# A change to a kernel

A Trainium2 kernel in Tile. Each change is traced through the code before it is run; then its result is given, and at the end why.

## The inputs

From the reference program:

~~~python
D_MODEL = 1024
BATCH = 1
SEQ = 2048
DEPTH = 1
DEC_BATCH = 8
DEC_SEQ = 8
PAST_LEN = 16384
PAGE_SIZE = 128
MIX_WIDTH = D_MODEL
HGRN_WIDTH = MIX_WIDTH // 2
CONV_WIDTH = MIX_WIDTH - HGRN_WIDTH
HGRN_HEAD_DIM = 128
HGRN_HEADS = HGRN_WIDTH // HGRN_HEAD_DIM
CONV_K = 3
D_FF = 4 * D_MODEL
CHUNK = 64
PROJ_WIDTH = 4 * HGRN_WIDTH + 3 * CONV_WIDTH
SPLITS = (HGRN_WIDTH, 2 * HGRN_WIDTH, 3 * HGRN_WIDTH, 4 * HGRN_WIDTH,
          4 * HGRN_WIDTH + CONV_WIDTH, 4 * HGRN_WIDTH + 2 * CONV_WIDTH)
ALPHA = float((2 * DEPTH) ** 0.25)
BETA = float((8 * DEPTH) ** -0.25)
LN_EPS = 1e-5
RMS_EPS = 1e-6
kernel_name = "hgrn2_shortconv_hybrid_step"
_first_inputs = setup_inputs
_narrow_inputs = setup_inputs
~~~

The reference program's inputs, by name, type and shape:

~~~text
x_prompt: float32 [1, 2048, 1024]
x_sample: float32 [8, 8, 1024]
state_hgrn: float32 [1, 8, 4, 128, 128]
state_conv: float32 [1, 8, 2, 512]
w_in: float32 [1, 1024, 3584]
lb_logits: float32 [1, 512]
conv_w: float32 [1, 3, 512]
onorm_g: float32 [1, 512]
w_out: float32 [1, 1024, 1024]
ln1_g: float32 [1, 1024]
ln1_b: float32 [1, 1024]
w_ff1: float32 [1, 1024, 4096]
w_ff2: float32 [1, 4096, 1024]
ln2_g: float32 [1, 1024]
ln2_b: float32 [1, 1024]
~~~

## The kernel

This version passes the check below.

~~~python
from contextlib import ExitStack
import numpy as np
import concourse.bass as bass
import concourse.tile as tile
from concourse import mybir
from concourse._compat import with_exitstack
F32 = mybir.dt.float32
F32R = mybir.dt.float32r
U8 = mybir.dt.uint8
AF = mybir.ActivationFunctionType
ALU = mybir.AluOpType
AX = mybir.AxisListType
P = 128
D = 1024
KT = D // P
SEQ = 2048
TB = 512
NB = SEQ // TB
NC = TB // P
NS = 64
SB = 1
NH = 4
NF = 32
FC = 4
ALPHA = float(2.0 ** 0.25)
LN_EPS = 1e-5
RMS_EPS = 1e-6
SLOT = TB + NS
NSLOT = 45
NCH = NF // FC
M_ORDER = (4, 5, 6, 7, 0, 1, 2, 3)
@with_exitstack
def hybrid_step(ctx, tc, a, o):
    nc = tc.nc
    v, s, g, te = nc.vector, nc.scalar, nc.gpsimd, nc.tensor
    cst = ctx.enter_context(tc.tile_pool(name="cst", bufs=1))
    pool = ctx.enter_context(tc.tile_pool(name="pool", bufs=1))
    psum = ctx.enter_context(tc.tile_pool(name="psum", bufs=8, space=bass.MemoryType.PSUM))
    count = [0]
    def new(shape, tag, bufs, dt=F32):
        count[0] += 1
        return pool.tile(list(shape), dt, tag=tag, bufs=bufs, name=f"{tag}{count[0]}")
    def S(shape=(P, SLOT), dt=F32):
        return new(shape, "S", NSLOT, dt)
    def TOK(dt=F32):
        return new((P, D), "tok", 8, dt)
    def SM(shape):
        return new(shape, "sm", 16)
    def SQ(shape):
        return new(shape, "sq", 10)
    def PS(shape=(P, 512)):
        count[0] += 1
        return psum.tile(list(shape), F32, tag="ps", bufs=8, name=f"ps{count[0]}")
    ident = cst.tile([P, P], F32, name="ident")
    masks = cst.tile([P, 5, NC * 64], U8, name="masks")
    smask = cst.tile([NS, 8], F32, name="smask")
    small = cst.tile([P, 36], F32, name="small")
    lnb = cst.tile([P, 4, D], F32, name="lnb")
    nhalf = cst.tile([P, NH], F32, name="nhalf")
    halo = cst.tile([P, 4, 2], F32, name="halo")
    lw = cst.tile([P, 6, NH], F32, name="lw")
    lbl, onorm, convw = small[:, 0:4], small[:, 4:8], small[:, 8:20]
    lngt, lnbt = small[:, 20:28], small[:, 28:36]
    lb, omlb = lw[:, 4, :], lw[:, 5, :]
    mask_f = S((P, 5, 64))
    def load_constants():
        nc.sync.dma_start(small, a["small"])
        nc.sync.dma_start(ident, a["ident"])
        nc.sync.dma_start(mask_f, a["masks"])
        nc.sync.dma_start(smask, a["smask"])
        g.memset(nhalf, -0.5)
        g.memset(halo, 0.0)
    def constants():
        v.tensor_reduce(lw[:, 0, :], lbl.unsqueeze(2), axis=AX.X, op=ALU.max)
        v.tensor_tensor(lw[:, 1, :], lbl, lw[:, 0, :], ALU.subtract)
        s.activation(lw[:, 2, :], lw[:, 1, :], AF.Exp)
        v.tensor_reduce(lw[:, 3, :], lw[:, 2, :].unsqueeze(2), axis=AX.X, op=ALU.add)
        v.reciprocal(lw[:, 0, :], lw[:, 3, :])
        v.tensor_tensor(lw[:, 1, :], lw[:, 2, :], lw[:, 0, :], ALU.mult)
        v.tensor_tensor(lb, lw[:, 1, :], lw[:, 1, :], ALU.subtract)
        v.tensor_scalar(omlb, lb, -1.0, 1.0, ALU.mult, ALU.add)
        v.tensor_copy(masks.rearrange("p l (c t) -> p l c t", c=NC),
                      mask_f.unsqueeze(2).to_broadcast([P, 5, NC, 64]))
    later = []
    def flush():
        while later:
            later.pop(0)()
    def split(hi, lo, src):
        s.activation(hi, src, AF.Copy)
        later.append(lambda: v.tensor_tensor(lo, src, hi.bitcast(F32), ALU.subtract))
    units, handles, stages = [], {}, {}
    at = {"dma": 0, "split": 0}
    def add_unit(src, scale=None, cols=D, use=None, spare=False):
        units.append((src, scale, cols, use, spare))
        return len(units) - 1
    def unit_dma():
        src, _, cols, _, _ = units[at["dma"]]
        st = TOK() if at["dma"] < 6 else new((P, D), "st", 3)
        nc.sync.dma_start(st[:, :cols], src)
        stages[at["dma"]] = st
        at["dma"] += 1
    def unit_split():
        i = at["split"]
        at["split"] += 1
        _, scale, _, use, spare = units[i]
        st = stages.pop(i)
        if use is not None:
            use(st)
            return
        wh = new((P, D), "wh", 4, F32R)
        if scale is None:
            s.activation(wh, st, AF.Copy)
        else:
            s.activation(wh, st, AF.Identity, scale=scale)
        def low():
            wl = TOK(F32R) if spare else new((P, D), "wl", 4, F32R)
            if scale is None:
                v.tensor_tensor(wl, st, wh.bitcast(F32), ALU.subtract)
            else:
                v.scalar_tensor_tensor(wl, st, scale, wh.bitcast(F32), ALU.mult, ALU.subtract)
            handles[i] = (wh, wl)
        later.append(low)
    def ahead(i):
        flush()
        while at["split"] < min(len(units), i):
            flush()
            if at["dma"] < min(len(units), at["split"] + 3):
                unit_dma()
            unit_split()
    def weights(i, kept=0):
        ahead(i + 4 - kept)
        return handles.pop(i)
    bg = []
    def pump():
        if bg:
            bg.pop(0)()
    def mm3(out, lh, ll, rh, rl, first, last):
        te.matmul(out, lh, rh, start=first, stop=False)
        te.matmul(out, lh, rl, start=False, stop=False)
        te.matmul(out, ll, rh, start=False, stop=last)
    def mm_pair(out, pair, rh, rl, first, last):
        te.matmul(out, pair, rh, start=first, stop=False)
        te.matmul(out, pair, rl, start=False, stop=last)
    def upper(bank):
        tmp = S((P, 512))
        s.activation(tmp[:NS], bank[NS:2 * NS, :], AF.Copy)
        return tmp[:NS]
    def ln_half(st, z, n, i):
        v.bn_stats(st[:n, 6 * i:6 * i + 6], z[:n, 512 * i:512 * i + 512])
    def ln_rstd(st, n):
        v.bn_aggr(st[:n, 12:14], st[:n, 0:12])
        v.tensor_scalar(st[:n, 14:15], st[:n, 13:14], LN_EPS, None, ALU.add)
        g.tensor_tensor(st[:n, 15:16], st[:n, 14:15], nhalf[:n, 0:1], ALU.pow)
    def ln_stats(z, n):
        st = SM((P, 17))
        for i in range(2):
            ln_half(st, z, n, i)
        ln_rstd(st, n)
        return st
    def layer_norm2(z, n, dst):
        st = [None]
        def a1():
            st[0] = ln_stats(z, n)
        def a2():
            v.scalar_tensor_tensor(z[:n], z[:n], st[0][:n, 12:13], lnb[:n, 2, :], ALU.subtract, ALU.mult)
        def a3():
            v.scalar_tensor_tensor(z[:n], z[:n], st[0][:n, 15:16], lnb[:n, 3, :], ALU.mult, ALU.add)
            nc.gpsimd.dma_start(dst, z[:n, :])
        return [a1, a2, a3]
    xt = [([], []) for _ in range(NB)]
    xpair = []
    plan = []
    def x_units(b):
        def use(st):
            for j in range(2):
                hi, lo = S((P, SLOT), F32R), S((P, SLOT), F32R)
                xt[b][0].append(hi)
                xt[b][1].append(lo)
                split(hi[:, 0:TB], lo[:, 0:TB], st[:, j * TB:(j + 1) * TB])
        def use_s(st):
            xpair.append(TOK(F32R))
            xp = xpair[0].rearrange("p (k t) -> p k t", t=P)
            split(xp[:, :, 0:NS], xp[:, :, NS:P], st[:, 0:KT * NS].rearrange("p (k t) -> p k t", t=NS))
            for k in range(KT):
                split(xt[b][0][k][:, TB:TB + NS], xt[b][1][k][:, TB:TB + NS], st[:, k * NS:(k + 1) * NS])
        return [(a["xt"][b, u], D, use) for u in range(4)] + ([(a["xst"], KT * NS, use_s)] if b == SB else [])
    def w_in(i):
        return add_unit(a["w_in"][i])
    for b in range(NB):
        pl = {}
        pl["m1"] = [w_in(0)]
        if b == 0:
            for src, cols, use in x_units(0):
                add_unit(src, cols=cols, use=use)
        pl["m1"] += [w_in(i) for i in (4, 1, 5, 2, 6, 3, 7)]
        pl["m2"] = [w_in(20 + i) for i in range(8)]
        pl["m3"] = [[w_in(8 + 3 * ct + j) for j in range(3)] for ct in range(4)]
        pl["tiles"] = [[0, 1], [2, 3, 4] if b == SB else [2, 3]]
        pl["m4"] = [[(m, add_unit(a["w_out"][m], scale=onorm[:, m:m + 1] if m < 4 else None)) for m in ms]
                    for ms in (M_ORDER, M_ORDER[:-2])]
        pl["nf"] = nf = 2 * FC + (2 if b == SB else 0)
        pl["f0"] = [[(f, add_unit(a["w_ff1"][f])) for f in range(n)] for n in (nf, nf - 2)]
        pl["ff"] = []
        nx = x_units(b + 1) if b + 1 < NB else []
        for c in range(NCH):
            row = []
            for k in range(4):
                u2 = add_unit(a["w_ff2"][c * 4 + k], spare=b == NB - 1 and c == NCH - 1 and k == 3)
                f = (c + 1) * FC + k
                u1 = add_unit(a["w_ff1"][f]) if nf <= f < NF else None
                if c >= NCH - 2 and nx:
                    src, cols, use = nx.pop(0)
                    add_unit(src, cols=cols, use=use)
                row.append((u2, u1))
            pl["ff"].append(row)
        for src, cols, use in nx:
            add_unit(src, cols=cols, use=use)
        plan.append(pl)
    for _ in range(6):
        unit_dma()
    load_constants()
    carry = None
    for b in range(NB):
        pl = plan[b]
        samp = b == SB
        ncols = TB + (NS if samp else 0)
        segs = [(0, 512)] if not samp else [(0, 256), (256, 320)]
        nt = NC + (1 if samp else 0)
        tsz = [P] * NC + ([NS] if samp else [])
        tcol = [c * P for c in range(nt)]
        if b == 0:
            while at["split"] < 7:
                if at["split"] >= 6:
                    unit_dma()
                unit_split()
                flush()
            constants()
        xh, xl = xt[b]
        qs, ks, fs, scs, kds = {}, {}, {}, {}, {}
        tot7 = SM((P, NH, NC))
        tot3 = SM((P, NH, 8)) if samp else None
        sscs, skds = {}, {}
        vg = {}
        gates, ready = [], []
        cath, catl = {}, {}
        def ptile(u):
            wh, wl = weights(u)
            banks = [PS() for _ in segs]
            for k in range(KT):
                for (c0, n), ps in zip(segs, banks):
                    mm3(ps[:, :n], wh[:, k * P:(k + 1) * P], wl[:, k * P:(k + 1) * P],
                        xh[k][:, c0:c0 + n], xl[k][:, c0:c0 + n], k == 0, k == KT - 1)
                if k == 3:
                    yield
            return banks
        def m1():
            for i in range(8):
                h, isf = i // 2, i % 2
                banks = yield from ptile(pl["m1"][i])
                if not isf:
                    q, sg = S(), S()
                    for (c0, n), ps in zip(segs, banks):
                        s.activation(sg[:, c0:c0 + n], ps[:, :n], AF.Sigmoid)
                    def silu(h=h, q=q, sg=sg, banks=banks):
                        for (c0, n), ps in zip(segs, banks):
                            v.tensor_tensor(q[:, c0:c0 + n], ps[:, :n], sg[:, c0:c0 + n], ALU.mult)
                        qs[h] = q
                    later.append(silu)
                else:
                    sp, sn = S(), S()
                    for (c0, n), ps in zip(segs, banks):
                        s.activation(sp[:, c0:c0 + n], ps[:, :n], AF.Sigmoid)
                        s.activation(sn[:, c0:c0 + n], ps[:, :n], AF.Sigmoid, scale=-1.0)
                    s.activation(sp[:, :ncols], sp[:, :ncols], AF.Identity, scale=omlb[:, h:h + 1],
                                 bias=lb[:, h:h + 1])
                    s.activation(sn[:, :ncols], sn[:, :ncols], AF.Copy, scale=omlb[:, h:h + 1])
                    fs[h], ks[h] = sp, sn
                    later.append(lambda h=h: ready.append(h))
                if b == 0 and i >= 4:
                    nc.sync.dma_start(lnb[:, i - 4, :], a["lnb"][:, i - 4, :])
                yield
        def m2():
            for part in range(2):
                banks = [PS() for _ in range(nt)]
                for u in range(4):
                    wh, wl = weights(pl["m2"][part * 4 + u])
                    for j in range(2):
                        k = 2 * u + j
                        for t in range(nt):
                            n = tsz[t]
                            cs = slice(tcol[t], tcol[t] + n)
                            rh, rl = wh[:, j * 512:(j + 1) * 512], wl[:, j * 512:(j + 1) * 512]
                            if t == NC:
                                mm_pair(banks[t], xpair[0][:, k * P:(k + 1) * P], rh, rl, k == 0, k == KT - 1)
                            else:
                                mm3(banks[t], xh[k][:, cs], xl[k][:, cs], rh, rl, k == 0, k == KT - 1)
                        yield
                for t in range(nt):
                    n = tsz[t]
                    if part == 0:
                        vg[t] = TOK()
                    z = vg[t][:n, part * 512:part * 512 + 512]
                    if t == NC:
                        up = upper(banks[t])
                        def gate_s(z=z, up=up, ps=banks[t], part=part):
                            if part == 0:
                                v.tensor_tensor(z, ps[:NS, :], up, ALU.add)
                                return
                            v.tensor_tensor(up, ps[:NS, :], up, ALU.add)
                            s.activation(z, up, AF.Sigmoid)
                            v.tensor_tensor(z, up, z, ALU.mult)
                            gates.append(True)
                        later.append(gate_s)
                    elif part == 0:
                        s.activation(vg[t][:n, 0:512], banks[t][:n, :], AF.Copy)
                    else:
                        s.activation(vg[t][:n, 512:1024], banks[t][:n, :], AF.Sigmoid)
                        def gate(z=vg[t][:n, 512:1024], ps=banks[t][:n, :]):
                            v.tensor_tensor(z, ps, z, ALU.mult)
                            gates.append(True)
                        later.append(gate)
            xpair.clear()
        ych, ycl = [], []
        ycp = S((P, 4, P), F32R) if samp else None
        def m3():
            for ct in range(4):
                w0, w1, w2 = (convw[:, ct * 3 + j:ct * 3 + j + 1] for j in range(3))
                banks = yield from ptile(pl["m3"][ct][0])
                cc = S()
                for (c0, n), ps in zip(segs, banks):
                    s.activation(cc[:, c0:c0 + n], ps[:, :n], AF.Copy)
                yield
                banks = yield from ptile(pl["m3"][ct][1])
                u = S()
                us = None
                v.tensor_copy(u[:, 0:2], halo[:, ct, :])
                for (c0, n), ps in zip(segs, banks):
                    m = min(n, TB - c0)
                    v.tensor_tensor(u[:, 2 + c0:2 + c0 + m], ps[:, :m], cc[:, c0:c0 + m], ALU.mult)
                    if m < n:
                        us = SQ((P, 8, 10))
                        nc.gpsimd.dma_start(us[:, :, 0:2], a["cbuf"][ct])
                        v.tensor_tensor(us[:, :, 2:10], ps[:, m:n].rearrange("p (b t) -> p b t", t=8),
                                        cc[:, TB:TB + NS].rearrange("p (b t) -> p b t", t=8), ALU.mult)
                v.tensor_copy(halo[:, ct, :], u[:, TB:TB + 2])
                t = S()
                s.activation(t[:, 0:TB], u[:, 0:TB], AF.Copy, scale=w0)
                def taps(t=t, u=u, us=us, w0=w0, w1=w1, w2=w2, ct=ct):
                    v.scalar_tensor_tensor(t[:, 0:TB], u[:, 1:1 + TB], w1, t[:, 0:TB], ALU.mult, ALU.add)
                    v.scalar_tensor_tensor(t[:, 0:TB], u[:, 2:2 + TB], w2, t[:, 0:TB], ALU.mult, ALU.add)
                    if samp:
                        ts_ = t[:, TB:TB + NS].rearrange("p (b t) -> p b t", t=8)
                        v.tensor_scalar(ts_, us[:, :, 0:8], w0, None, ALU.mult)
                        v.scalar_tensor_tensor(ts_, us[:, :, 1:9], w1, ts_, ALU.mult, ALU.add)
                        v.scalar_tensor_tensor(ts_, us[:, :, 2:10], w2, ts_, ALU.mult, ALU.add)
                        nc.gpsimd.dma_start(o["cs"][ct], us[:, :, 8:10])
                later.append(taps)
                yield
                banks = yield from ptile(pl["m3"][ct][2])
                for (c0, n), ps in zip(segs, banks):
                    v.tensor_tensor(t[:, c0:c0 + n], ps[:, :n], t[:, c0:c0 + n], ALU.mult)
                hi, lo = S((P, SLOT), F32R), S((P, SLOT), F32R)
                split(hi[:, :TB], lo[:, :TB], t[:, :TB])
                if samp:
                    split(ycp[:, ct, 0:NS], ycp[:, ct, NS:P], t[:, TB:ncols])
                ych.append(hi)
                ycl.append(lo)
                yield
            if b == NB - 1:
                nc.gpsimd.dma_start(o["cp"], halo)
        def head(h):
            q, k, f = qs[h], ks[h], fs[h]
            q3 = q[:, :TB].rearrange("p (c t) -> p c t", t=P)
            k3 = k[:, :TB].rearrange("p (c t) -> p c t", t=P)
            sc = S((P, NC, P))
            scs[h] = sc
            sch = sc.rearrange("p c t -> p (c t)")
            if samp:
                ssc = SQ((P, NS))
                sscs[h] = ssc
            tt = S()
            cur, off, end = f, 0, 0
            for lev in range(-1, 7):
                ps = PS((P, NC, P))
                L = 1 << max(lev, 0)
                for c in range(NC):
                    for x, y, w in (((0, 0, P),), ((0, 32, 32), (64, 96, 32)), ((0, 64, 64),))[max(lev - 4, 0)]:
                        te.matmul(ps[x:x + w, c, y:y + w], k3[:, c, x:x + w], q3[:, c, y:y + w], start=True, stop=True)
                if samp and lev < 3:
                    ps2 = PS()
                    te.matmul(ps2[:NS, :NS], k[:, TB:TB + NS], q[:, TB:TB + NS], start=True, stop=True)
                if lev < 0:
                    v.tensor_tensor(sc, ps, ident.unsqueeze(1).to_broadcast([P, NC, P]), ALU.mult)
                    if samp:
                        v.tensor_tensor(ssc[:NS, :], ps2[:NS, :NS], ident[:NS, :NS], ALU.mult)
                    v.tensor_tensor(q[:, :ncols], q[:, :ncols], f[:, :ncols], ALU.mult)
                    yield
                    continue
                if lev > 4:
                    for x in range(0, P, 2 * L):
                        v.tensor_copy(sc[x:x + L, :, x + L:x + 2 * L], ps[x:x + L, :, x + L:x + 2 * L])
                else:
                    v.copy_predicated(
                        sch.rearrange("p (j r l) -> p j r l", r=2, l=L)[:, :, 1, :],
                        masks[:, lev, :].rearrange("p (j l) -> p j l", l=L),
                        ps.rearrange("p c t -> p (c t)").rearrange("p (j r l) -> p j r l", r=2, l=L)[:, :, 1, :],
                    )
                if samp and lev < 3:
                    v.copy_predicated(
                        ssc[:NS, :].rearrange("p (j r l) -> p j r l", r=2, l=L)[:, :, 1, :],
                        masks[:NS, lev, 0:NS // 2].rearrange("p (j l) -> p j l", l=L),
                        ps2[:NS, :NS].rearrange("p (j r l) -> p j r l", r=2, l=L)[:, :, 1, :],
                    )
                cols = ncols if lev < 3 else TB
                n2 = cols // (2 * L)
                tv = cur[:, off:off + 2 * n2].rearrange("p (j r) -> p j r", r=2)
                qv = q[:, :cols].rearrange("p (j r l) -> p j r l", r=2, l=L)
                kv = k[:, :cols].rearrange("p (j r l) -> p j r l", r=2, l=L)
                v.tensor_tensor(qv[:, :, 1, :], qv[:, :, 1, :], tv[:, :, 0:1].to_broadcast([P, n2, L]), ALU.mult)
                v.tensor_tensor(kv[:, :, 0, :], kv[:, :, 0, :], tv[:, :, 1:2].to_broadcast([P, n2, L]), ALU.mult)
                if lev == 6:
                    v.tensor_tensor(tot7[:, h, :], tv[:, :, 0], tv[:, :, 1], ALU.mult)
                else:
                    noff = end
                    end = noff + n2
                    v.tensor_tensor(tt[:, noff:noff + n2], tv[:, :, 0], tv[:, :, 1], ALU.mult)
                    cur, off = tt, noff
                    if samp and lev == 2:
                        v.tensor_copy(tot3[:, h, :], tt[:, noff + TB // 8:noff + TB // 8 + 8])
                yield
            ps = PS((P, NC, P))
            for c in range(NC):
                te.transpose(ps[:, c, :], k3[:, c, :], ident)
            kd = S((P, NC, P))
            s.activation(kd, ps, AF.Copy)
            kds[h] = kd
            if samp:
                ps2 = PS()
                te.transpose(ps2[:NS, :P], k[:, TB:TB + NS], ident)
                skd = SQ((P, P))
                s.activation(skd[:NS, :], ps2[:NS, :P], AF.Copy)
                skds[h] = skd
            yield
        def out_stages(c, pso, n):
            ms = SM((P, 12))
            og = S((P, NH, P))
            for h in range(NH):
                s.activation(og[:n, h, :], pso[:n, h, :], AF.Square, scale=float(P ** -0.5),
                             accum_out=ms[:n, h:h + 1])
            yield
            v.tensor_scalar(ms[:n, 4:8], ms[:n, 0:4], RMS_EPS, None, ALU.add)
            g.tensor_tensor(ms[:n, 8:12], ms[:n, 4:8], nhalf[:n, :], ALU.pow)
            yield
            for h in range(NH):
                s.activation(og[:n, h, :], pso[:n, h, :], AF.Copy, scale=ms[:n, 8 + h:9 + h])
            yield
            v.tensor_tensor(og[:n], og[:n], vg.pop(c)[:n, 512:1024].rearrange("p (h d) -> p h d", d=P), ALU.mult)
            yield
            pst = PS((P, NH, P))
            for h in range(NH):
                te.transpose(pst[:, h, :n], og[:n, h, :], ident[:n, :n])
            if c == NC:
                cath[c] = hi = S((P, NH, P), F32R)
                split(hi[:, :, 0:NS], hi[:, :, NS:P], pst[:, :, :n])
            else:
                cath[c], catl[c] = S((P, NH, P), F32R), S((P, NH, P), F32R)
                split(cath[c], catl[c], pst)
            yield
        def chunks():
            nonlocal carry
            while len(kds) < NH or len(vg) < nt:
                yield
            sts = [carry]
            for c in range(NC):
                psu = PS((P, NH, P))
                for h in range(NH):
                    te.matmul(psu[:, h, :], kds[h][:, c, :], vg[c][:, h * P:(h + 1) * P], start=True, stop=True)
                st, old = S((P, NH, P)), sts[-1]
                if old is None:
                    v.tensor_copy(st, psu)
                else:
                    for h in range(NH):
                        v.scalar_tensor_tensor(st[:, h, :], old[:, h, :], tot7[:, h, c:c + 1], psu[:, h, :],
                                               ALU.mult, ALU.add)
                sts.append(st)
                yield
            kds.clear()
            carry = sts[NC]
            if b == NB - 1:
                nc.gpsimd.dma_start(o["hp"].rearrange("h k v -> k h v"), carry)
            while len(gates) < nt:
                yield
            live = []
            c = 0
            smp = sample() if samp else None
            while c < NC or live or smp:
                for gen in list(live):
                    if next(gen, 0) == 0:
                        live.remove(gen)
                if c < NC:
                    pso = PS((P, NH, P))
                    old = sts[c]
                    for h in range(NH):
                        te.matmul(pso[:, h, :], scs[h][:, c, :], vg[c][:, h * P:(h + 1) * P], start=True,
                                  stop=old is None)
                        if old is not None:
                            te.matmul(pso[:, h, :], qs[h][:, c * P:(c + 1) * P], old[:, h, :], start=False, stop=True)
                    sts[c] = None
                    gen = out_stages(c, pso, P)
                    next(gen)
                    live.append(gen)
                    c += 1
                elif smp:
                    r = next(smp, 0)
                    if r == 0:
                        smp = None
                    elif r is not None:
                        gen = out_stages(NC, r, NS)
                        next(gen)
                        live.append(gen)
                yield
        def sample():
            vs = vg[NC]
            pso = PS((P, NH, P))
            s0s = {}
            def load(h):
                s0s[h] = [S((P, 4, P)), S((P, 4, P))]
                for i in range(2):
                    nc.sync.dma_start(s0s[h][i], a["s0"][4 * i:4 * i + 4, h].rearrange("b k d -> k b d"))
            load(0)
            load(1)
            qmask = S((P, 8, NS))
            nc.sync.dma_start(qmask, a["qmask"])
            yield
            for h in range(NH):
                s0 = s0s.pop(h)
                vm = [S((P, 4, P)), S((P, 4, P))]
                for i in range(2):
                    v.tensor_tensor(vm[i][:NS], vs[:NS, h * P:(h + 1) * P].unsqueeze(1).to_broadcast([NS, 4, P]),
                                    smask[:, 4 * i:4 * i + 4].unsqueeze(2).to_broadcast([NS, 4, P]), ALU.mult)
                qm = S((P, 8, NS))
                v.tensor_tensor(qm, qs[h][:, TB:TB + NS].unsqueeze(1).to_broadcast([P, 8, NS]), qmask, ALU.mult)
                yield
                te.matmul(pso[:NS, h, :], sscs[h][:NS, :], vs[:NS, h * P:(h + 1) * P], start=True, stop=False)
                for bb in range(8):
                    te.matmul(pso[:NS, h, :], qm[:, bb, :], s0[bb // 4][:, bb % 4, :], start=False, stop=bb == 7)
                for i in range(2):
                    psu = PS((P, 4, P))
                    te.matmul(psu.rearrange("p b d -> p (b d)"), skds[h][:NS, :],
                              vm[i][:NS].rearrange("p b d -> p (b d)"), start=True, stop=True)
                    v.tensor_tensor(s0[i], s0[i], tot3[:, h, 4 * i:4 * i + 4].unsqueeze(2).to_broadcast([P, 4, P]),
                                    ALU.mult)
                    v.tensor_tensor(s0[i], s0[i], psu, ALU.add)
                    nc.gpsimd.dma_start(o["hs"][4 * i:4 * i + 4, h].rearrange("b k d -> k b d"), s0[i])
                if h + 2 < NH:
                    load(h + 2)
                yield
            yield pso
        def recur():
            live, nxt = [], 0
            while live or nxt < NH:
                if nxt < NH and nxt in ready:
                    live.append(head(nxt))
                    nxt += 1
                if len(live) < 2:
                    yield
                for gen in list(live):
                    if next(gen, 0) == 0:
                        live.remove(gen)
                    else:
                        yield
            yield from chunks()
        rec = recur()
        rec_done = False
        def rec_step():
            nonlocal rec_done
            if not rec_done:
                rec_done = next(rec, 0) == 0
        def main():
            yield from m1()
            yield from m2()
            yield from m3()
        for i, _ in enumerate(main()):
            rec_step()
            if i >= 16 and i % (2 if samp else 4) == 0:
                rec_step()
            pump()
        while bg:
            pump()
        xt[b] = None
        xh = xl = None
        x1 = {}
        x1h = [S((P, SLOT), F32R) for _ in range(KT)]
        x1l = [S((P, SLOT), F32R) for _ in range(KT)]
        def norm_steps(tl):
            steps = [([], []) for _ in range(8)]
            sts, tmps = {}, {}
            def stats(t):
                sts[t] = ln_stats(x1[t], tsz[t])
            def scale(t):
                st, n = sts[t], tsz[t]
                v.scalar_tensor_tensor(st[:n, 16:17], st[:n, 12:13], -1.0, st[:n, 15:16], ALU.mult, ALU.mult)
                s.activation(x1[t][:n, :], x1[t][:n, :], AF.Identity, scale=st[:n, 15:16], bias=st[:n, 16:17])
            def flip(t, i):
                n = tsz[t]
                ps = PS((P, 4, P))
                for j in range(4):
                    k = 4 * i + j
                    te.transpose(ps[:, j, :n], x1[t][:n, k * P:(k + 1) * P], ident[:n, :n])
                tmp = tmps[t, i] = S((P, 4, P))
                if i == 0:
                    for j in range(4):
                        k = 4 * i + j
                        s.activation(tmp[:, j, :n], ps[:, j, :n], AF.Identity, scale=lngt[:, k:k + 1],
                                     bias=lnbt[:, k:k + 1])
                else:
                    gt, bt = (x[:, 4 * i:4 * i + 4].unsqueeze(2).to_broadcast([P, 4, n]) for x in (lngt, lnbt))
                    v.tensor_tensor(tmp[:, :, :n], ps[:, :, :n], gt, ALU.mult)
                    v.tensor_tensor(tmp[:, :, :n], tmp[:, :, :n], bt, ALU.add)
            def part(t, i):
                tmp = tmps.pop((t, i))
                for j in range(4):
                    k = 4 * i + j
                    cs = slice(tcol[t], tcol[t] + tsz[t])
                    split(x1h[k][:, cs], x1l[k][:, cs], tmp[:, j, :tsz[t]])
            at_ = 2
            for i, t in enumerate(tl):
                steps[i][0].append(lambda t=t: stats(t))
                steps[i + 1][0].append(lambda t=t: scale(t))
                for k in range(2):
                    steps[at_][1].append(lambda t=t, k=k: flip(t, k))
                    steps[at_ + 1][0].append(lambda t=t, k=k: part(t, k))
                    at_ += 1 if tsz[t] == P else k
            return steps
        lnq = []
        def before():
            if lnq:
                for f in lnq[0][0]:
                    f()
        def after():
            if lnq:
                for f in lnq.pop(0)[1]:
                    f()
        def drain():
            while lnq:
                before()
                after()
        def affine(t, dh):
            z = x1[t][:tsz[t], dh * 512:dh * 512 + 512]
            for i, op in enumerate((ALU.mult, ALU.add)):
                v.tensor_tensor(z, z, lnb[:tsz[t], i, dh * 512:dh * 512 + 512], op)
        def add_sum(z, bank, t, scaled):
            up = upper(bank) if t == NC else None
            if scaled:
                v.scalar_tensor_tensor(z, z, ALPHA, bank[:tsz[t], :], ALU.mult, ALU.add)
            else:
                v.tensor_tensor(z, z, bank[:tsz[t], :], ALU.add)
            if up is not None:
                v.tensor_tensor(z, z, up, ALU.add)
        held = []
        def twice(passes, i):
            us = passes[i]
            if i == 1:
                yield held.pop()
                ahead(us[2][1] + 1)
                yield held.pop()
            for j, (x, u) in enumerate(us):
                w = weights(u, 1 if i == 0 and j == len(us) - 1 else 0)
                if i == 0 and j >= len(us) - 2:
                    held.append((x, w))
                yield x, w
        for ps_i, tl in enumerate(pl["tiles"]):
            for t in tl:
                n = tsz[t]
                x1[t] = TOK()
                src = a["x"][b * TB + t * P:b * TB + t * P + n, :] if t < NC else a["xs"]
                nc.sync.dma_start(x1[t][:n, :], src)
            banks = {(t, dh): PS() for t in tl for dh in range(2)}
            for i, (m, (wh, wl)) in enumerate(twice(pl["m4"], ps_i)):
                before()
                if m < 4:
                    while not all(t in cath for t in tl):
                        rec_step()
                    flush()
                for t in tl:
                    cs = slice(tcol[t], tcol[t] + P)
                    for dh in range(2):
                        ds_ = slice(dh * 512, dh * 512 + 512)
                        if t == NC:
                            mm_pair(banks[t, dh], cath[t][:, m, :] if m < 4 else ycp[:, m - 4, :],
                                    wh[:, ds_], wl[:, ds_], i == 0, i == 7)
                        else:
                            lh, ll = ((cath[t][:, m, :], catl[t][:, m, :]) if m < 4
                                      else (ych[m - 4][:, cs], ycl[m - 4][:, cs]))
                            mm3(banks[t, dh], lh, ll, wh[:, ds_], wl[:, ds_], i == 0, i == 7)
                rec_step()
                after()
            for t in tl:
                n = tsz[t]
                for dh in range(2):
                    ds_ = slice(dh * 512, dh * 512 + 512)
                    add_sum(x1[t][:n, ds_], banks[t, dh], t, True)
            drain()
            lnq += norm_steps(tl)
        cath, catl, ych, ycl = {}, {}, [], []
        hid, hidp = {}, {}
        def ff1(f, w, sg):
            wh, wl = w
            before()
            if f not in hid:
                hid[f] = (S((P, SLOT), F32R), S((P, SLOT), F32R))
            hi, lo = hid[f]
            banks = [PS() for _ in sg]
            for k in range(KT):
                for (c0, n), ps in zip(sg, banks):
                    mm3(ps[:, :n], wh[:, k * P:(k + 1) * P], wl[:, k * P:(k + 1) * P],
                        x1h[k][:, c0:c0 + n], x1l[k][:, c0:c0 + n], k == 0, k == KT - 1)
            r = S()
            for (c0, n), ps in zip(sg, banks):
                s.activation(r[:, c0:c0 + n], ps[:, :n], AF.Relu)
            a0, a1 = sg[0][0], sg[-1][0] + sg[-1][1]
            s.activation(r[:, a0:a1], r[:, a0:a1], AF.Square)
            split(hi[:, a0:min(a1, TB)], lo[:, a0:min(a1, TB)], r[:, a0:min(a1, TB)])
            if a1 > TB:
                if f // FC not in hidp:
                    hidp[f // FC] = S((P, FC, P), F32R)
                hp = hidp[f // FC][:, f % FC, :]
                split(hp[:, 0:NS], hp[:, NS:P], r[:, TB:a1])
            after()
        for f, w in twice(pl["f0"], 0):
            ff1(f, w, [(0, 256)])
        drain()
        flush()
        for t in range(nt):
            lnq += [([lambda t=t: affine(t, 0)], []), ([], [])]
        for f, w in twice(pl["f0"], 1):
            ff1(f, w, [(256, ncols - 256)])
        for t in range(nt):
            lnq += [([lambda t=t: affine(t, 1)], [])]
        def accumulate(c, t, dh, bank):
            add_sum(x1[t][:tsz[t], dh * 512:dh * 512 + 512], bank, t, c == 0)
        def ff2(bank, t, f, w, j, first, last):
            hi, lo = hid[f]
            cs = slice(tcol[t], tcol[t] + P)
            rh, rl = (x[:, j * 512:(j + 1) * 512] for x in w)
            if t == NC:
                mm_pair(bank, hidp[f // FC][:, f % FC, :], rh, rl, first, last)
            else:
                mm3(bank, hi[:, cs], lo[:, cs], rh, rl, first, last)
        def dst(t):
            return o["y"][b * TB + t * P:b * TB + t * P + tsz[t], :] if t < NC else o["ys"]
        for c in range(NCH):
            if b == NB - 1 and c == NCH - 1:
                ws = [weights(pl["ff"][c][i][0]) for i in range(4)]
                for t in range(nt):
                    n = tsz[t]
                    st = SM((P, 17))
                    for dh in range(2):
                        bank = PS()
                        for i in range(FC):
                            ff2(bank, t, c * FC + i, ws[dh * 2 + i // 2], i % 2, i == 0, i == FC - 1)
                        accumulate(c, t, dh, bank)
                        ln_half(st, x1[t], n, dh)
                    ln_rstd(st, n)
                    for dh in range(2):
                        ds_ = slice(dh * 512, dh * 512 + 512)
                        z = x1[t][:n, ds_]
                        v.scalar_tensor_tensor(z, z, st[:n, 12:13], lnb[:n, 2, ds_], ALU.subtract, ALU.mult)
                        v.scalar_tensor_tensor(z, z, st[:n, 15:16], lnb[:n, 3, ds_], ALU.mult, ALU.add)
                        nc.sync.dma_start(dst(t)[:, ds_], z)
                break
            for dh in range(2):
                banks = [PS() for _ in range(nt)]
                for u in range(2):
                    u2, u1 = pl["ff"][c][dh * 2 + u]
                    w = weights(u2)
                    for j in range(2):
                        for t in range(nt):
                            ff2(banks[t], t, c * FC + 2 * u + j, w, j, u == 0 and j == 0, u == 1 and j == 1)
                            if c == 0:
                                before()
                                after()
                    if u == 1:
                        for t in range(nt):
                            accumulate(c, t, dh, banks[t])
                    if u1 is not None:
                        ff1((c + 1) * FC + dh * 2 + u, weights(u1), segs)
            for f in range(c * FC, (c + 1) * FC):
                del hid[f]
            hidp.pop(c, None)
        for t in range(nt):
            bg.extend(layer_norm2(x1[t], tsz[t], dst(t)))
        x1 = x1h = x1l = None
def _masks():
    m = np.zeros((P, 5, 64), np.float32)
    for lev in range(5):
        L = 1 << lev
        for i in range(64):
            j = i // L
            m[2 * j * L:(2 * j + 1) * L, lev, i] = 1
    return m
def _layout(i):
    f = {k: np.asarray(x) for k, x in i.items()}
    x = f["x_prompt"][0]
    xs = f["x_sample"].reshape(NS, D)
    out = {}
    out["x"] = x
    out["xs"] = xs
    out["xt"] = x.reshape(NB, TB, 4, 2, P).transpose(0, 2, 4, 3, 1).reshape(NB, 4, P, 2 * TB)
    out["xst"] = xs.reshape(NS, KT, P).transpose(2, 1, 0).reshape(P, KT * NS)
    w = f["w_in"][0]
    def cols(lo, n):
        return w[:, lo:lo + n * P].reshape(KT, P, n, P).transpose(2, 1, 0, 3).reshape(n, P, D)
    q, fg = cols(0, 4), cols(512, 4)
    bb, cc, hh = cols(2048, 4), cols(2560, 4), cols(3072, 4)
    conv = np.stack([cc, hh, bb], 1).reshape(12, P, D)
    tok = w[:, 1024:2048].reshape(4, 2, P, 2, 512).transpose(3, 0, 2, 1, 4).reshape(8, P, D)
    out["w_in"] = np.concatenate([q, fg, conv, tok], 0)
    out["w_out"] = f["w_out"][0].reshape(8, P, D)
    out["w_ff1"] = f["w_ff1"][0].reshape(KT, P, NF, P).transpose(2, 1, 0, 3).reshape(NF, P, D)
    out["w_ff2"] = (f["w_ff2"][0].reshape(NF // FC, 2, 2, P, 2, 512).transpose(0, 4, 1, 3, 2, 5)
                    .reshape(NF // FC * 4, P, D))
    out["s0"] = f["state_hgrn"][0]
    out["cbuf"] = f["state_conv"][0].reshape(8, 2, 4, P).transpose(2, 3, 0, 1)
    out["small"] = np.concatenate([
        f["lb_logits"][0].reshape(4, P).T, f["onorm_g"][0].reshape(4, P).T,
        f["conv_w"][0].reshape(3, 4, P).transpose(2, 1, 0).reshape(P, 12),
        f["ln1_g"][0].reshape(KT, P).T, f["ln1_b"][0].reshape(KT, P).T], 1)
    ln = np.stack([f["ln1_g"][0], f["ln1_b"][0], f["ln2_g"][0], f["ln2_b"][0]], 0)
    out["lnb"] = np.broadcast_to(ln[None], (P, 4, D))
    out["ident"] = np.eye(P, dtype=np.float32)
    out["masks"] = _masks()
    sm = np.zeros((NS, 8), np.float32)
    for t in range(NS):
        sm[t, t // 8] = 1.0
    out["smask"] = sm
    out["qmask"] = np.broadcast_to(sm.T[None], (P, 8, NS))
    return {k: np.ascontiguousarray(x) for k, x in out.items()}
_OUTS = {"y": (SEQ, D), "ys": (NS, D), "hp": (NH, P, P), "cp": (P, 4, 2), "hs": (8, NH, P, P), "cs": (4, P, 8, 2)}
def kernel(**inputs):
    import concourse.bacc as _bacc
    from concourse.bass_utils import run_bass_kernel_spmd as _run
    arrays = _layout(inputs)
    nc = _bacc.Bacc("TRN2", target_bir_lowering=False, num_devices=1)
    a = {k: nc.dram_tensor(f"in_{k}", x.shape, mybir.dt.from_np(x.dtype), kind="ExternalInput").ap()
         for k, x in arrays.items()}
    o = {k: nc.dram_tensor(f"out_{k}", sh, F32, kind="ExternalOutput").ap() for k, sh in _OUTS.items()}
    with tile.TileContext(nc) as tc:
        with tc.manual_schedule():
            hybrid_step(tc, a, o)
    r = _run(nc, [{f"in_{k}": x for k, x in arrays.items()}], core_ids=[0])
    got = {k: np.asarray(r.results[0][f"out_{k}"]) for k in _OUTS}
    return (
        got["y"].reshape(1, SEQ, D),
        got["ys"].reshape(8, 8, D),
        got["hp"].reshape(1, 1, NH, P, P),
        np.ascontiguousarray(got["cp"].transpose(2, 1, 0)).reshape(1, 1, 2, 512),
        got["hs"].reshape(1, 8, NH, P, P),
        np.ascontiguousarray(got["cs"].transpose(2, 3, 0, 1)).reshape(1, 8, 2, 512),
    )
~~~

## The check

Each version is built for the chip and then run in the instruction-level simulator with its race detector on. The run must end, and the outputs must be finite and agree with the reference within bounds. A version can fail by a data race, a semaphore race, a deadlock, NaN or inf, wrong values, a read of memory that it has not written, or a refusal by the build. The simulator fills memory that was never written with NaN and refuses most reads of bytes that still belong to an earlier tile. Tile gives a tile its slot at its first write; tiles of one tag take their slots in the order in which the code first writes them, while other ready work may be reordered; a deadlock over slots is found when the kernel is built.

## Change 1, to the kernel above

~~~diff
--- before.py
+++ after.py
@@ -26,7 +26,7 @@
 LN_EPS = 1e-5
 RMS_EPS = 1e-6
 SLOT = TB + NS
-NSLOT = 45
+NSLOT = 29
 NCH = NF // FC
 M_ORDER = (4, 5, 6, 7, 0, 1, 2, 3)
 @with_exitstack
@@ -44,6 +44,8 @@
         return new(shape, "S", NSLOT, dt)
     def TOK(dt=F32):
         return new((P, D), "tok", 8, dt)
+    def X():
+        return [[new((P, 4, SLOT), "X", 4, F32R) for _ in range(2)] for _ in range(2)]
     def SM(shape):
         return new(shape, "sm", 16)
     def SQ(shape):
@@ -167,23 +169,24 @@
             v.scalar_tensor_tensor(z[:n], z[:n], st[0][:n, 15:16], lnb[:n, 3, :], ALU.mult, ALU.add)
             nc.gpsimd.dma_start(dst, z[:n, :])
         return [a1, a2, a3]
-    xt = [([], []) for _ in range(NB)]
+    xt = {}
     xpair = []
     plan = []
     def x_units(b):
-        def use(st):
-            for j in range(2):
-                hi, lo = S((P, SLOT), F32R), S((P, SLOT), F32R)
-                xt[b][0].append(hi)
-                xt[b][1].append(lo)
-                split(hi[:, 0:TB], lo[:, 0:TB], st[:, j * TB:(j + 1) * TB])
+        def use(st, u):
+            if u == 0:
+                xt[b] = X()
+            hi, lo = (x[u // 2][:, 2 * (u % 2):2 * (u % 2) + 2, 0:TB] for x in xt[b])
+            split(hi, lo, st.rearrange("p (k t) -> p k t", t=TB))
         def use_s(st):
             xpair.append(TOK(F32R))
             xp = xpair[0].rearrange("p (k t) -> p k t", t=P)
-            split(xp[:, :, 0:NS], xp[:, :, NS:P], st[:, 0:KT * NS].rearrange("p (k t) -> p k t", t=NS))
-            for k in range(KT):
-                split(xt[b][0][k][:, TB:TB + NS], xt[b][1][k][:, TB:TB + NS], st[:, k * NS:(k + 1) * NS])
-        return [(a["xt"][b, u], D, use) for u in range(4)] + ([(a["xst"], KT * NS, use_s)] if b == SB else [])
+            src = st[:, 0:KT * NS].rearrange("p (k t) -> p k t", t=NS)
+            split(xp[:, :, 0:NS], xp[:, :, NS:P], src)
+            for i in range(2):
+                hi, lo = (x[i][:, :, TB:TB + NS] for x in xt[b])
+                split(hi, lo, src[:, 4 * i:4 * i + 4, :])
+        return [(a["xt"][b, u], D, lambda st, u=u: use(st, u)) for u in range(4)] + ([(a["xst"], KT * NS, use_s)] if b == SB else [])
     def w_in(i):
         return add_unit(a["w_in"][i])
     for b in range(NB):
@@ -206,7 +209,7 @@
             row = []
             for k in range(4):
                 u2 = add_unit(a["w_ff2"][c * 4 + k], spare=b == NB - 1 and c == NCH - 1 and k == 3)
-                f = (c + 1) * FC + k
+                f = (c + 2) * FC + k
                 u1 = add_unit(a["w_ff1"][f]) if nf <= f < NF else None
                 if c >= NCH - 2 and nx:
                     src, cols, use = nx.pop(0)
@@ -235,7 +238,7 @@
                 unit_split()
                 flush()
             constants()
-        xh, xl = xt[b]
+        xh, xl = ([x[k // 4][:, k % 4, :] for k in range(KT)] for x in xt[b])
         qs, ks, fs, scs, kds = {}, {}, {}, {}, {}
         tot7 = SM((P, NH, NC))
         tot3 = SM((P, NH, 8)) if samp else None
@@ -548,8 +551,9 @@
                     psu = PS((P, 4, P))
                     te.matmul(psu.rearrange("p b d -> p (b d)"), skds[h][:NS, :],
                               vm[i][:NS].rearrange("p b d -> p (b d)"), start=True, stop=True)
-                    v.tensor_tensor(s0[i], s0[i], tot3[:, h, 4 * i:4 * i + 4].unsqueeze(2).to_broadcast([P, 4, P]),
-                                    ALU.mult)
+                    for bb in range(4):
+                        s.activation(s0[i][:, bb, :], s0[i][:, bb, :], AF.Copy,
+                                     scale=tot3[:, h, 4 * i + bb:4 * i + bb + 1])
                     v.tensor_tensor(s0[i], s0[i], psu, ALU.add)
                     nc.gpsimd.dma_start(o["hs"][4 * i:4 * i + 4, h].rearrange("b k d -> k b d"), s0[i])
                 if h + 2 < NH:
@@ -582,16 +586,16 @@
             yield from m3()
         for i, _ in enumerate(main()):
             rec_step()
-            if i >= 16 and i % (2 if samp else 4) == 0:
+            if i >= 16 and i % (3 if samp else 4) == 0:
                 rec_step()
             pump()
         while bg:
             pump()
-        xt[b] = None
+        del xt[b]
         xh = xl = None
         x1 = {}
-        x1h = [S((P, SLOT), F32R) for _ in range(KT)]
-        x1l = [S((P, SLOT), F32R) for _ in range(KT)]
+        x1g = X()
+        x1h, x1l = ([x[k // 4][:, k % 4, :] for k in range(KT)] for x in x1g)
         def norm_steps(tl):
             steps = [([], []) for _ in range(8)]
             sts, tmps = {}, {}
@@ -608,21 +612,12 @@
                     k = 4 * i + j
                     te.transpose(ps[:, j, :n], x1[t][:n, k * P:(k + 1) * P], ident[:n, :n])
                 tmp = tmps[t, i] = S((P, 4, P))
-                if i == 0:
-                    for j in range(4):
-                        k = 4 * i + j
-                        s.activation(tmp[:, j, :n], ps[:, j, :n], AF.Identity, scale=lngt[:, k:k + 1],
-                                     bias=lnbt[:, k:k + 1])
-                else:
-                    gt, bt = (x[:, 4 * i:4 * i + 4].unsqueeze(2).to_broadcast([P, 4, n]) for x in (lngt, lnbt))
-                    v.tensor_tensor(tmp[:, :, :n], ps[:, :, :n], gt, ALU.mult)
-                    v.tensor_tensor(tmp[:, :, :n], tmp[:, :, :n], bt, ALU.add)
+                gt, bt = (x[:, 4 * i:4 * i + 4].unsqueeze(2).to_broadcast([P, 4, n]) for x in (lngt, lnbt))
+                v.tensor_tensor(tmp[:, :, :n], ps[:, :, :n], gt, ALU.mult)
+                v.tensor_tensor(tmp[:, :, :n], tmp[:, :, :n], bt, ALU.add)
             def part(t, i):
-                tmp = tmps.pop((t, i))
-                for j in range(4):
-                    k = 4 * i + j
-                    cs = slice(tcol[t], tcol[t] + tsz[t])
-                    split(x1h[k][:, cs], x1l[k][:, cs], tmp[:, j, :tsz[t]])
+                hi, lo = (x[i][:, :, tcol[t]:tcol[t] + tsz[t]] for x in x1g)
+                split(hi, lo, tmps.pop((t, i))[:, :, :tsz[t]])
             at_ = 2
             for i, t in enumerate(tl):
                 steps[i][0].append(lambda t=t: stats(t))
@@ -716,9 +711,9 @@
                     mm3(ps[:, :n], wh[:, k * P:(k + 1) * P], wl[:, k * P:(k + 1) * P],
                         x1h[k][:, c0:c0 + n], x1l[k][:, c0:c0 + n], k == 0, k == KT - 1)
             r = S()
+            a0, a1 = sg[0][0], sg[-1][0] + sg[-1][1]
             for (c0, n), ps in zip(sg, banks):
                 s.activation(r[:, c0:c0 + n], ps[:, :n], AF.Relu)
-            a0, a1 = sg[0][0], sg[-1][0] + sg[-1][1]
             s.activation(r[:, a0:a1], r[:, a0:a1], AF.Square)
             split(hi[:, a0:min(a1, TB)], lo[:, a0:min(a1, TB)], r[:, a0:min(a1, TB)])
             if a1 > TB:
@@ -752,22 +747,40 @@
         for c in range(NCH):
             if b == NB - 1 and c == NCH - 1:
                 ws = [weights(pl["ff"][c][i][0]) for i in range(4)]
+                sts = [SM((P, 17)) for _ in range(nt)]
+                def scaled(t):
+                    st = sts[t]
+                    v.scalar_tensor_tensor(st[:, 16:17], st[:, 12:13], -1.0, st[:, 15:16], ALU.mult, ALU.mult)
+                    s.activation(x1[t], x1[t], AF.Identity, scale=st[:, 15:16], bias=st[:, 16:17])
+                def stored(t):
+                    for dh in range(2):
+                        ds_ = slice(dh * 512, dh * 512 + 512)
+                        z = x1[t][:, ds_]
+                        v.tensor_tensor(z, z, lnb[:, 2, ds_], ALU.mult)
+                        g.tensor_tensor(z, z, lnb[:, 3, ds_], ALU.add)
+                        nc.sync.dma_start(dst(t)[:, ds_], z)
                 for t in range(nt):
-                    n = tsz[t]
-                    st = SM((P, 17))
                     for dh in range(2):
                         bank = PS()
                         for i in range(FC):
                             ff2(bank, t, c * FC + i, ws[dh * 2 + i // 2], i % 2, i == 0, i == FC - 1)
+                        if dh == 1 and t > 0:
+                            scaled(t - 1)
                         accumulate(c, t, dh, bank)
-                        ln_half(st, x1[t], n, dh)
-                    ln_rstd(st, n)
-                    for dh in range(2):
-                        ds_ = slice(dh * 512, dh * 512 + 512)
-                        z = x1[t][:n, ds_]
-                        v.scalar_tensor_tensor(z, z, st[:n, 12:13], lnb[:n, 2, ds_], ALU.subtract, ALU.mult)
-                        v.scalar_tensor_tensor(z, z, st[:n, 15:16], lnb[:n, 3, ds_], ALU.mult, ALU.add)
-                        nc.sync.dma_start(dst(t)[:, ds_], z)
+                        ln_half(sts[t], x1[t], P, dh)
+                    ln_rstd(sts[t], P)
+                    if t > 0:
+                        stored(t - 1)
+                t, st = nt - 1, sts[nt - 1]
+                v.scalar_tensor_tensor(st[:, 16:17], st[:, 12:13], -1.0, st[:, 15:16], ALU.mult, ALU.mult)
+                lo, hi = x1[t][:, :512], x1[t][:, 512:]
+                s.activation(lo, lo, AF.Identity, scale=st[:, 15:16], bias=st[:, 16:17])
+                v.scalar_tensor_tensor(hi, hi, st[:, 12:13], lnb[:, 2, 512:], ALU.subtract, ALU.mult)
+                v.scalar_tensor_tensor(hi, hi, st[:, 15:16], lnb[:, 3, 512:], ALU.mult, ALU.add)
+                nc.sync.dma_start(dst(t)[:, 512:], hi)
+                v.tensor_tensor(lo, lo, lnb[:, 2, :512], ALU.mult)
+                v.tensor_tensor(lo, lo, lnb[:, 3, :512], ALU.add)
+                nc.scalar.dma_start(dst(t)[:, :512], lo)
                 break
             for dh in range(2):
                 banks = [PS() for _ in range(nt)]
@@ -784,13 +797,13 @@
                         for t in range(nt):
                             accumulate(c, t, dh, banks[t])
                     if u1 is not None:
-                        ff1((c + 1) * FC + dh * 2 + u, weights(u1), segs)
+                        ff1((c + 2) * FC + dh * 2 + u, weights(u1), segs)
             for f in range(c * FC, (c + 1) * FC):
                 del hid[f]
             hidp.pop(c, None)
         for t in range(nt):
             bg.extend(layer_norm2(x1[t], tsz[t], dst(t)))
-        x1 = x1h = x1l = None
+        x1 = x1g = x1h = x1l = None
 def _masks():
     m = np.zeros((P, 5, 64), np.float32)
     for lev in range(5):
~~~

### Trace

1. The hunks in order.
 - `NSLOT` 45→29; a helper `X()` makes four `[P, 4, SLOT]` F32R tiles, tag "X", 4 buffers.
 - `x_units` writes half-tiles of `xt[b]`; `use_s` splits sample columns by fours; `xh, xl` become lists of views.
 - `f = (c + 2) * FC + k`, with a matching change at the `ff1` call: the first feed-forward matmul runs one chunk earlier.
 - `sample` scales `s0` with four activations instead of one vector multiply.
 - The extra recurrence step for the sample block goes from `i % 2` to `i % 3`.
 - `x1h`/`x1l` become views of `x1g = X()`; `flip` uses vector for both halves; `part` splits a half at once.
 - `a0, a1` moves up with no effect. The last chunk is re-pipelined with `sts`, `scaled`, `stored` and a scalar-queue DMA.

2. Space. Sixteen S slots of 576·4 = 2304 bytes go, 36864 bytes in all. X adds 4·(4·576·4) = 36864. The sum is unchanged.

3. Does the view indexing agree with k? Unit u holds k = 2u, 2u+1. It writes `x[u // 2][:, 2 * (u % 2):...]`, and readers use `x[k // 4][:, k % 4, :]`. For u=3, k=6,7: tile 1, rows 2,3. Agreed. `st.rearrange("p (k t) -> p k t", t=TB)` gives 2×512, the shape of `hi`. `part(t, i)` writes half i, and `flip` fills it with k = 4i+j. Columns 512:576 are written for block 1 only, and `segs` reads them only there.

4. One `X()` takes all four buffers. Is `xt[b]` finished before `x1g` is first written? `part` runs from `lnq` after m4's first pass, and every `xh` matmul is emitted in `main()`. Closed.

5. Is `x1g` finished before `xt[b+1]` is written? The last reader is `ff1` for f=31, at c=5, k=3. Units run: u2(c5,k3)=j, f31=j+1, u2(c6,k0)=j+2, x0=j+3. `weights(j)` calls `ahead(j+4)`, so x0's `s.activation(hi, ...)` is emitted before f31's matmuls and waits for a slot they hold. Is there a cycle?

 - f31's weights are unit j+1, and both halves are emitted before x0's split. The PE work in front, the c5 k3 `ff2` matmuls, reads `hid[22]`, `hid[23]` and weights j, all emitted earlier.
 - f31's banks: in block 1, five dh banks plus two for f30 plus two for f31 is nine against eight. One can come from f30's Relu, emitted in the previous `ff1`, before x0's split, on the scalar engine. It is not behind the blocked activation.
 - The `upper` copy in block 1's accumulate is behind x0 on scalar, and x0's low subtract comes on vector after accumulate. f31's matmuls need neither.

 So f31 runs, the slots free, and x0 proceeds: a wait, no cycle. Only x0 needs this; x1 is unit j+5, split after f31 is emitted. Python names do not hold slots: the passing loops keep `w` bound while a fifth `wh` is made.

6. Is 29 S slots enough? Block 1 is the worst case. `main` yields 16+16+24 = 56 times. Heads become ready at yields 4, 8, 12 and 16.
 - Around yield 20: q, sp, sn for four heads = 12, sc 4, tt 4, carry 1, two `upper` temporaries: 23.
 - Stepping `recur` with extras at 18, 21, ..., 54: head 3 ends at 37, states are built through 39, and the output loop starts at 40.
 - At 40: scs 4, qs 4, states 5, conv pair 2, ycp 1, cc 1, og 1: 18.
 - At 43: carry 1, og 3, cath/catl 2, s0 4, qmask 1, qs 4, conv 4, ycp 1, t 1: 21.
 - Second step of 45: cath/catl 8, s0 4, qmask 1, vm 2, qm 1, qs 3, carry 1, conv 4, ycp 1, cc 1: 26.
 - At 47: s0 4, qmask 1, vm 2, qm 1, cath 8, carry 1, qs 2, conv 4, ycp 1, and u, t 2: 26.
 - Sampling finishes inside `main`. In m4 the set is conv 8, ycp 1, cath 9, carry 1 = 19, plus a few `tmp`. It fits.

7. S slots in the feed-forward with the earlier `ff1`. Chunk c starts with eight hidden f. dh=0 adds two: ten f, 20 slots. In dh=1, f 0,1 of the chunk are read for the last time before the third is created, so 9, then 8. Block 1 adds up to 3 `hidp`, carry 1, r 2 and upper 1: 27. It fits. Block 1 already has ten f from `nf`, and its first `u1` is f=10.

8. Chunk coverage: c=0 makes 8..11 (10, 11 in block 1), and c=5 makes 28..31. c=6 gives f≥32, None. Every chunk's `hid` exists before `ff2`. `lnq` at c=0: four-tile blocks have 6 entries left and 8 pops before the first accumulate; block 1 has 7 and 10. `affine` therefore precedes accumulate.

9. Operands. `scale=tot3[:, h, 4*i+bb:4*i+bb+1]` is `[P, 1]`; the Trainium skill's ScalarE page allows a per-partition pointer for scale. `s0` is rewritten after its matmul reads, which Tile orders. `flip` takes one PSUM input and one broadcast SBUF input, within the PSUM page's limit of one PSUM tensor input for VectorE.

10. Last chunk: block 3 has nt=4 with all 128 rows, so the full `x1[t]` and `st` slices are written. `scaled(t-1)` follows `ln_rstd(t-1)`; `stored(t-1)` follows `scaled`. Scale rstd and bias −mean·rstd give the normalised value. GpSimd's add has only SBUF operands. For the last tile, hi applies (z−mean)·g·rstd+b, lo normalises then applies g and b, on disjoint columns. Four `SM` tiles fit in 16. The four held weights use wh 4, wl 3 and the spare TOK, as `spare` arranges.

11. Weighing: the riskiest access is x0's write into "X" ahead of f31's matmuls. It closes because f31's weights and banks come from work emitted before that write. S peaks at about 27 of 29. Nothing found breaks values or coverage; the remaining risk is a miscounted slot or the builder's treatment of the early slot request. The forecast is a pass, with deadlock as the next likeliest.

Verdict before the run: it passes the check (chance of passing: 80 in 100).

### Result

The version passed the check.

## Why change 1 passed

A near version deadlocked:

~~~text
DeadlockException: Deadlock detected!
Tile X674_4162 (needed by I-4166, InstActivation from kernel.py::94) is waiting for a slot of tag 'X' of pool 'pool' (bufs=4); all of that tag's slots are held by X251_1607, X252_1608, X253_1609, X254_1610.
Tile st696_4272 (needed by I-4273, InstDMACopy from kernel.py::104) is waiting for a slot of tag 'st' of pool 'pool' (bufs=3); all of that tag's slots are held by st673_4160, st686_4204, st689_4234.
If the tiles on a line above must be live at the same time, raise bufs= for their tag or give some of them another tag.
  line 859, in kernel: with tile.TileContext(nc) as tc:
~~~

From that version to this one (the hunks that bear on the fault; 4 others are left out):

~~~diff
--- before.py
+++ after.py
@@ -213,5 +210,5 @@
             for k in range(4):
                 u2 = add_unit(a["w_ff2"][c * 4 + k], spare=b == NB - 1 and c == NCH - 1 and k == 3)
-                f = (c + 1) * FC + k
+                f = (c + 2) * FC + k
                 u1 = add_unit(a["w_ff1"][f]) if nf <= f < NF else None
                 if c >= NCH - 2 and nx:
@@ -796,5 +798,5 @@
                             accumulate(c, t, dh, banks[t])
                     if u1 is not None:
-                        ff1((c + 1) * FC + dh * 2 + u, weights(u1), segs)
+                        ff1((c + 2) * FC + dh * 2 + u, weights(u1), segs)
             for f in range(c * FC, (c + 1) * FC):
                 del hid[f]
~~~

The riskiest place is the reuse of tag "X". One `X()` fills all four buffers, so the next block's x split cannot write until the last `ff1` has read `x1g`.

`f = (c + 2) * FC + k` keeps it right. It puts f=31 at chunk 5, k=3, while x units start at `c >= NCH - 2`, chunk 6. With unit j the `w_ff2` of chunk 5, k=3, f=31 is j+1 and x0 is j+3. `weights(j)` splits through j+3, so x0's split precedes f=31's matmuls, but those need only weights emitted before it.

The near version had `f = (c + 1) * FC + k` with the same eight-f start, so f=28 to 31 fell in chunk 6, among the x units. There x0 comes before f=29's unit. Its scalar activation waits for X slots that f=29 to 31 must read first, and the weight splits for f=29 stand behind it. The message matches: X674 waits in an InstActivation, likely x0's `s.activation(hi, src, AF.Copy)`, and X251 to X254 are likely `x1g`. The st696 wait likely follows, since st673 is likely x0's stage.

The kernel before the change also had `(c + 1)`; there x was split into separate tiles from 45 "S" slots. The rule comes from the message and the code.

On a chip. No chip run of this version is shown, and a pass in the simulator leaves that open.

The trace in hindsight. Step 5 decided it: its unit order and the point that f=31's weights and banks precede x0's split recount correctly, and the pass settles that doubt.

Step 8 has false counts. "four-tile blocks have 6 entries left and 8 pops": the second pass runs 8 `ff1` calls against 8 entries, leaving 0, and 4 more are added, so 4 entries remain. Before the first accumulate come 16 `ff2` pops and one from `ff1` of f=8, 17 in all. "block 1 has 7 and 10": the values are 5 and 20. `affine` still precedes accumulate.

Step 6's 23 around yield 20 is too high: each `sp` is last read at level 0, which heads 0 to 2 have passed by then, and the first `upper` copy comes only after yield 23. Step 6's slot count at 47 recounts, and step 7's 27 of 29 is an upper estimate. The pass settles that 29 slots do not deadlock, not the exact peak.

To carry over. When separate tiles are merged into one tag whose buffers are all live at once, find the last reader of the old set in the prefetch order. Check that its weights are emitted before the first write of the next set on the same in-order engine.
